# A change to a kernel

A Trainium2 kernel in raw Bass. Each change is traced through the code before it is run; then its result is given, and at the end why.

## The inputs

From the reference program:

~~~python
D_MODEL = 1024
BATCH = 1
SEQ = 256
DEPTH = 4
N_MIXERS = 3
MEM_LEN = 256
BLOCK = 128
ROPE_THETA = 10000.0
NEG = -1e30
LN_EPS = 1e-5
RMS_EPS = 1e-6
A_HEADS = 16
A_KV_HEADS = 4
A_HEAD_DIM = 64
A_WINDOW = 128
LRU_WIDTH = D_MODEL
LRU_BLOCKS = 4
LRU_BLOCK_W = LRU_WIDTH // LRU_BLOCKS
LRU_CONV = 4
LRU_C = 8.0
C_HEADS = 8
C_NOPE = 128
C_ROPE = 64
C_V = 128
C_Q_RANK = 384
C_KV_RANK = 256
X_HEADS = 4
X_HEAD_DIM = D_MODEL // X_HEADS
D_FF = 2816
FFN_CONV = 3
ALPHA = (2.0 * DEPTH) ** 0.25
BETA = (8.0 * DEPTH) ** -0.25
N_A = (DEPTH + 2) // 3
N_B = (DEPTH + 1) // 3
N_C = DEPTH // 3
DEPTH_2 = 2
HEAD_DIM = 64
N_HEADS_TOTAL = D_MODEL // HEAD_DIM
N_MEM_HEADS = 4
N_MIX_HEADS = N_HEADS_TOTAL - N_MEM_HEADS
D_MIX = N_MIX_HEADS * HEAD_DIM
D_MEMQ = N_MEM_HEADS * HEAD_DIM
MEM_TOKENS = 256
CONV_WIDTH = 3
Q_BLOCK = 128
DILATED_BRANCHES = ((128, 1), (512, 4), (2048, 16))
N_MIXERS_2 = 2
N_A_LAYERS = (DEPTH_2 + 1) // 2
N_B_LAYERS = DEPTH_2 // 2
NORM_EPS = 1e-6
def setup_inputs(seed=0):
    out = dict(first_inputs(seed))
    for name, value in second_inputs(seed + 1).items():
        if name != "x":
            out[name + "_2"] = value
    return out
def setup_inputs(seed=0):
    import zlib
    import numpy as np
    out = dict(_drawn_inputs(seed))
    spreads = {}
    factors = {'a_sinks': 4.158,
     'b_conv_b': 6.776,
     'b_b_rgate': 8.0,
     'b_b_igate': 8.0,
     'c_q_norm': 8.0,
     'c_kv_norm': 8.0,
     'f_conv_b': 8.0,
     'norm_mem_2': 4.576,
     'conv_b_2': 2.719}
    for name, (base, spread) in spreads.items():
        noise = np.random.default_rng([zlib.crc32(name.encode()), seed]).standard_normal(out[name].shape)
        drawn = base * np.exp(spread * noise) if base else spread * noise
        out[name] = __import__('jax').numpy.asarray(drawn.astype(out[name].dtype))
    for name, factor in factors.items():
        out[name] = (out[name] * factor).astype(out[name].dtype)
    return out
~~~

## The kernel

This version passes the check below. Parts that the changes do not touch are left out, as marked.

~~~python
from contextlib import ExitStack, contextmanager
import concourse.bass as bass
from concourse import mybir
F32 = mybir.dt.float32
F32R = mybir.dt.float32r
ACT = mybir.ActivationFunctionType
ALU = mybir.AluOpType
AX = mybir.AxisListType.X
P = 128
SEQ = 256
TB = SEQ // P
D = 1024
KT = D // P
# ... lines 14 to 19 left out
FT = FF // P
TAPS = 3
A_HEADS, A_KV, HD = 16, 4, 64
C_HEADS, C_NOPE, C_ROPE, C_V, C_QR, C_KVR = 8, 128, 64, 128, 384, 256
X_HEADS, X_HD = 4, 256
LRU_TAPS, LRU_C = 4, 8.0
MIX_HEADS, MEM_HEADS = 12, 4
D_MIX, D_MEMQ = MIX_HEADS * HD, MEM_HEADS * HD
# ... lines 28 to 30 left out
BANK = 512
class Count:
# ... lines 33 to 35 left out
    def up(self, ins):
        ins.then_inc(self.sem, self.by)
        self.n += 1
        return self.now()
    def now(self):
        return (self, self.n, self.prog.loop is not None)
# ... lines 42 to 46 left out
        self.done = Count(prog, name)
# ... lines 48 to 68 left out
class Program:
# ... lines 70 to 91 left out
    def sbuf(self, name, shape, dt=F32):
        return self.ctx.enter_context(self.nc.sbuf_tensor(name, shape, dt))
class Split:
    def __init__(self, prog, name, tiles):
        self.hi = prog.sbuf(name + "_hi", [P, tiles, SEQ], F32R)
        self.lo = prog.sbuf(name + "_lo", [P, tiles, SEQ], F32R)
        self.ready, self.busy = [[]] * tiles, []
class WeightStream:
# ... lines 100 to 102 left out
        self.hi = prog.sbuf("w_hi", [P, RING, UNIT], F32R)
        self.lo = prog.sbuf("w_lo", [P, RING, UNIT], F32R)
# ... lines 105 to 107 left out
        self.used = Count(prog, "w_used")
# ... lines 109 to 118 left out
    def split(self):
# ... lines 120 to 124 left out
        p.act.wait(self.landed[s].at(v // RING + 1), self.used.at(v - RING + 1))
# ... lines 126 to 135 left out
    def take(self, src):
        u, p = self.next, self.prog
        self.next += 1
        s, (_, k, n) = u % RING, src.shape
        p.sp.wait(self.lo_done.at(u - RING + 1))
        self.landed[s].up(p.nc.sync.dma_start(
            self.raw[:, s, 0:k * n].rearrange("p (k n) -> p k n", k=k), src))
        self.catch_up()
        p.pe.wait(self.lo_done.at(u + 1))
        return [t[:, s, 0:k * n].rearrange("p (k n) -> p k n", k=k) for t in (self.hi, self.lo)]
def product(nc, out, stat, mov, first, last):
    nc.tensor.matmul(out, stat[0], mov[0], start=first, stop=False)
    nc.tensor.matmul(out, stat[0], mov[1], start=False, stop=False)
    return nc.tensor.matmul(out, stat[1], mov[0], start=False, stop=last)
def rows(ap, n=P):
    return ap.rearrange("(k p) n -> p k n", p=n)
class Model:
    def __init__(self, nc, ctx, t, total):
# ... lines 154 to 162 left out
        self.psum = ctx.enter_context(nc.psum_tensor("psum", [P, 8, BANK], F32))
        self.bank_free = [[] for _ in range(8)]
        self.turn = 0
        self.x_tok = p.sbuf("x_tok", [P, TB, D])
        self.n_tok = p.sbuf("n_tok", [P, TB, D])
        self.x_ready, self.n_busy = [], []
        self.normed, self.squared, self.factor = [None] * TB, [None] * TB, [None] * TB
        self.xt = Split(p, "xt", KT)
# ... lines 171 to 179 left out
        self.mask = p.sbuf("mask", [P, P + SEQ])
# ... lines 181 to 184 left out
        self.kt = p.sbuf("kt", [P, KT, SEQ])
        self.v = p.sbuf("v", [P, TB, D])
        self.qrt = p.sbuf("qrt", [P, 4, SEQ])
        self.krt = p.sbuf("krt", [P, SEQ])
        self.e = p.sbuf("e", [P, 2, 2, TB * SEQ])
        self.pt = p.sbuf("pt", [P, 2, 2, TB * SEQ])
        self.tok = p.sbuf("tok", [P, TB, D])
        self.tok_busy = []
# ... lines 193 to 201 left out
        for dst, src in ((self.ident[:], t["c_ident"]), (self.rope_cos[:], rows(t["c_cos"])),
                         (self.rope_sin[:], rows(t["c_sin"]))):
            self.load(dst, src, (), self.const_loads)
        self.consts = self.const_loads.now()
    def load(self, dst, src, after=(), count=None):
        if count is None:
            count = self.loads[self.load_turn % len(self.loads)]
            self.load_turn += 1
            self.pool.wait(count.now())
        self.pool.wait(*after)
        with self.nc.allow_non_contiguous_dma(reason="small parameter"):
            ins = self.nc.gpsimd.dma_start(dst, src)
        return count.up(ins)
    def bank(self, wide=False):
        k = self.turn % 8 if wide else 4 + self.turn % 4
        self.turn += 1
        self.pe.wait(*self.bank_free[k])
        return k
    def params(self):
# ... lines 221 to 223 left out
        batches, self.col = [], {}
# ... lines 225 to 234 left out
        batches.append(("lru", [tile(t["b_conv_w"][0]), tile(t["b_conv_b"]), tile(t["b_b_rgate"]),
                                tile(t["b_b_igate"]), tile(t["b_lambda"]), tile(t["c_q_norm"]),
                                tile(t["c_kv_norm"])]))
        total = sum(a.shape[0] for _, parts in batches for a in parts)
# ... lines 239 to 242 left out
        for j, (name, parts) in enumerate(batches):
            if name is not None:
                self.col[name] = at
# ... lines 246 to 251 left out
        self.par_loaded = self.par_loads.now()
    def turn_params(self):
        for src, r, at in self.par_jobs:
            k = self.bank()
            m = self.pe([self.par_loaded, self.consts],
                        lambda e: e.transpose(self.psum[:, k, 0:r], src, self.ident[0:r, 0:r]))
            m = self.act([m], lambda e: e.copy(self.par[:, at:at + r], self.psum[:, k, 0:r]))
            self.bank_free[k] = [m]
        self.par_ready = m
        self.dve.wait(m)
    def cols(self, name, off, n):
        a = self.col[name] + off
        return self.par[:, a:a + n]
    def split_out(self, dst, tiles, src, after=(), scale=None):
        hi, lo = dst.hi[:, tiles, :], dst.lo[:, tiles, :]
        m = self.act([*after, *dst.busy], lambda e: e.copy(hi, src))
        m2 = self.dve([m], lambda e: e.tensor_tensor(lo, src, hi.bitcast(F32), ALU.subtract))
        for j in range(tiles.start, tiles.stop):
            dst.ready[j] = [m2]
        return m2
    def to_features(self, src, ntiles, dst, tile0, after, gain=None, bias=None):
        banks, marks = {}, {}
        for b in range(TB):
            self.pe.wait(self.consts)
            self.pe.wait(after[b])
            for j in range(ntiles):
                if j % 2 == 0 and b == 0:
                    banks[j] = self.bank()
                k = banks[j - j % 2]
                ins = self.nc.tensor.transpose(
                    self.psum[:, k, (j % 2) * SEQ + b * P:(j % 2) * SEQ + (b + 1) * P], src(b, j), self.ident[:])
                if b == TB - 1 and (j % 2 == 1 or j == ntiles - 1):
                    marks[j - j % 2] = self.pe.done.up(ins)
        scaled = None
        for j, m in marks.items():
            k, nt = banks[j], min(2, ntiles - j)
            out = self.psum[:, k, :].rearrange("p (a n) -> p a n", a=2)
            tiles = slice(tile0 + j, tile0 + j + nt)
            if gain is None:
                self.bank_free[k] = [self.split_out(dst, tiles, out[:, 0:nt, :], [m])]
                continue
            f = self.fresh_turn % 2
            self.fresh_turn += 1
            tmp = self.fresh[:, f]
            m1 = self.act([m, *self.fresh_busy[f]], lambda e: e.activation(
                tmp[:, 0, :], out[:, 0, :], ACT.Identity, scale=gain[:, j:j + 1],
                bias=0.0 if bias is None else bias[:, j:j + 1]))
            if nt == 2:
                g = gain[:, j + 1:j + 2]
                if bias is None:
                    m1 = self.dve([m1], lambda e: e.tensor_scalar(tmp[:, 1, :], out[:, 1, :], g, None, ALU.mult))
                else:
                    m1 = self.dve([m1], lambda e: e.tensor_scalar(
                        tmp[:, 1, :], out[:, 1, :], g, bias[:, j + 1:j + 2], ALU.mult, ALU.add))
            self.bank_free[k] = [m1]
            if scaled is not None:
                self.split_scaled(dst, *scaled)
            scaled = (f, tiles, nt, m1)
        if scaled is not None:
            self.split_scaled(dst, *scaled)
    def split_scaled(self, dst, f, tiles, nt, m):
        self.fresh_busy[f] = [self.split_out(dst, tiles, self.fresh[:, f, 0:nt, :], [m])]
    def rsqrt(self, src, col, eps, after):
        r = self.norm[:, col:col + 2]
        m = self.dve(after, lambda e: e.tensor_scalar(r, src, eps, None, ALU.add))
        return self.pool([m, self.half_neg], lambda e: e.tensor_tensor(r, r, self.eps_pow[:], ALU.pow))
    def feature_out(self, out, unit, x, x0=0):
        hi, lo = unit
        n = hi.shape[1]
        for k in range(n):
            self.pe.wait(x.ready[x0 + k])
# ... lines 323 to 331 stand in the diff
                tb = slice(b * P, (b + 1) * P)
                for k in range(kn):
                    self.pe.wait(x.ready[k0 + k])
                    ins = product(self.nc, outs[b], (x.hi[:, k0 + k, tb], x.lo[:, k0 + k, tb]),
                                  (hi[:, k, :], lo[:, k, :]), k0 + k == 0, k0 + k == ktiles - 1)
            k0 += kn
            m = self.w.used.up(ins)
        x.busy = [m]
        return m
    def project_features(self, w, col0, tiles, dst, x, scale=None):
        j0 = 0
        if w.shape[0] == D:
            ks = [self.bank(), self.bank()]
            units = [self.w.take(rows(w)[:, :, col0 + j * P:col0 + (j + 1) * P]) for j in range(2)]
            for k in range(KT):
                self.pe.wait(x.ready[k])
                for (hi, lo), b in zip(units, ks):
                    ins = product(self.nc, self.psum[:, b, 0:SEQ], (hi[:, k, :], lo[:, k, :]),
                                  (x.hi[:, k, :], x.lo[:, k, :]), k == 0, k == KT - 1)
                    if k == KT - 1:
                        m = self.w.used.up(ins)
                        d = dst[:, ks.index(b), :]
                        if scale is None:
                            m1 = self.act([m], lambda e: e.copy(d, self.psum[:, b, 0:SEQ]))
                        else:
                            m1 = self.act([m], lambda e: e.activation(d, self.psum[:, b, 0:SEQ], ACT.Copy,
                                                                      scale=scale))
                        self.bank_free[b] = [m1]
            j0 = 2
        for j in range(j0, tiles, 2):
            nt = min(2, tiles - j)
            k = self.bank()
            out = self.psum[:, k, :].rearrange("p (a n) -> p a n", a=2)
            for a in range(nt):
                c = col0 + (j + a) * P
                unit = self.w.take(rows(w)[:, :, c:c + P])
                m = self.w.used.up(self.feature_out(out[:, a, :], unit, x))
            d = dst[:, j:j + nt, :]
            if scale is None:
                m1 = self.act([m], lambda e: e.copy(d, out[:, 0:nt, :]))
            else:
                m1 = self.act([m], lambda e: e.activation(d, out[:, 0:nt, :], ACT.Copy, scale=scale))
# ... lines 374 to 385 stand in the diff
        for b in range(TB):
            self.pe.wait(*self.bank_free[2 * b])
        m = self.token_out([self.psum[:, 2 * b, :] for b in range(TB)], half(0), x, KT)
        for b in range(TB):
            self.pe.wait(*self.bank_free[2 * b + 1])
        self.w.hold = self.w.next
        for b in range(TB):
            part_done(b, 0, m)
        units = [self.w.take(src) for src in half(1)]
        for b in range(TB):
            tb = slice(b * P, (b + 1) * P)
            for k in range(KT):
                hi, lo = units[k // 2]
                ins = product(self.nc, self.psum[:, 2 * b + 1, :], (x.hi[:, k, tb], x.lo[:, k, tb]),
                              (hi[:, k % 2, :], lo[:, k % 2, :]), k == 0, k == KT - 1)
                if b == TB - 1 and k % 2 == 1:
                    m = self.w.used.up(ins)
            if b < TB - 1:
                m = self.pe.done.up(ins)
# ... lines 405 to 407 left out
    def rope(self, src, heads, b, dst, after):
        src = src.rearrange("p (h d) -> p h d", d=HD)
        cos = self.rope_cos[:, b, :].unsqueeze(1).broadcast_to([P, heads, HD])
        sin = self.rope_sin[:, b, :].unsqueeze(1).broadcast_to([P, heads, HD])
        swap = self.swap[:, 0:heads * HD].rearrange("p (h d) -> p h d", d=HD)
        h = HD // 2
        self.dve(after, lambda e: e.tensor_tensor(dst, src, cos, ALU.mult))
        self.dve(self.swap_busy, lambda e: e.tensor_tensor(swap[:, :, 0:h], src[:, :, h:HD], sin[:, :, 0:h],
                                                           ALU.mult))
        m = self.dve([], lambda e: e.tensor_tensor(swap[:, :, h:HD], src[:, :, 0:h], sin[:, :, h:HD], ALU.mult))
        done = self.dve([m], lambda e: e.tensor_tensor(dst, dst, swap, ALU.add))
        self.swap_busy = [done]
        return m, done
    def turn_half(self, half, ntiles, dst, done):
        m = self.turn_tokens(lambda b, i: self.tok[:, b, half * BANK + i * P:half * BANK + (i + 1) * P],
                             ntiles, dst, [done])
        self.tok_half_busy[half] = self.tok_busy
        return m
    def rotated(self, w, col, n, half, dst, waiting):
        ks, outs, m = self.project_tokens(w, col, n, self.xt)
        for b in range(TB):
            read, done = self.rope(outs[b], n // HD, b, self.tok[:, b, half * BANK:half * BANK + n].rearrange(
                "p (h d) -> p h d", d=HD), [m, *self.tok_half_busy[half]])
            self.bank_free[ks[b]] = [read]
        if waiting is not None:
            self.turn_half(*waiting)
        return (half, n // P, dst, done)
    def turn_tokens(self, src, ntiles, dst, after):
        for j in range(0, ntiles, 2):
            nt = min(2, ntiles - j)
            k = self.bank()
            out = self.psum[:, k, :].rearrange("p (a n) -> p a n", a=2)
            self.pe.wait(*after)
            for a in range(nt):
                for b in range(TB):
                    ins = self.nc.tensor.transpose(out[:, a, b * P:(b + 1) * P], src(b, j + a), self.ident[:])
            m = self.pe.done.up(ins)
            m1 = self.act([m], lambda e: e.copy(dst[:, j:j + nt, :], out[:, 0:nt, :]))
            self.bank_free[k] = [m1]
        self.tok_busy = [m]
        return m1
    def attend(self, groups, per, score, value, dst, ready, scale=1.0, mask=False, row_add=None,
               sink=None):
        nc = self.nc
        if mask:
            self.dve.wait(*self.mask_in)
            keys = [slice(0, P), slice(P, P + SEQ)]
            turned = [(slice(0, SEQ), 0), (slice(SEQ, SEQ + P), P)]
            width = P + SEQ
        else:
            keys = [slice(b * SEQ, (b + 1) * SEQ) for b in range(TB)]
            turned = [(slice(c * SEQ, (c + 1) * SEQ), 0) for c in range(TB)]
            width = TB * SEQ
        self.pe.wait(*ready)
        pt_busy, e_busy = [[], []], [[], []]
        def scores(g):
            banks = []
            for h in groups[g][0]:
                k = self.bank(wide=True)
                banks.append((k, self.pe.done.up(score(h, lambda b: self.psum[:, k, keys[b]]))))
            return banks
        def exponentials(g, banks):
# ... lines 470 to 474 left out
            for i, (h, (k, m)) in enumerate(zip(heads, banks)):
                src = self.psum[:, k, :]
                if mask:
                    e = self.e[:, s, i, :]
                    if row_add is None:
                        m = self.dve([m], lambda v: v.scalar_tensor_tensor(
                            e[:, 0:width], src[:, 0:width], scale, self.mask[:, 0:width],
                            ALU.mult, ALU.add))
                    else:
                        for b in range(TB):
                            m = self.dve([m], lambda v: v.scalar_tensor_tensor(
                                e[:, keys[b]], src[:, keys[b]], row_add(h, b), self.mask[:, keys[b]],
                                ALU.add, ALU.add))
                    self.bank_free[k] = [m]
# ... lines 489 to 496 left out
            if sink is not None:
                h0 = heads[0] * TB
                m = self.dve([m], lambda v: v.tensor_tensor(mx, mx, sink[:, h0:h0 + n], ALU.max))
            nm_done = m = self.dve([m], lambda v: v.tensor_scalar(
                nm, mx, -(1.0 if mask else scale), None, ALU.mult))
            if sink is not None:
# ... lines 503 to 505 left out
            for i, (src, k) in enumerate(sources):
# ... lines 507 to 527 left out
        def normalise(group):
            s, heads, tiles, sm, rs, after, es = group
            if sink is not None:
                after = self.dve([after], lambda v: v.tensor_tensor(sm, sm, es, ALU.add))
# ... lines 532 to 562 left out
        for g in range(n + 2):
# ... lines 564 to 567 left out
            if out is not None:
                k, tiles, m = out
                nt = tiles.stop - tiles.start
                part = self.psum[:, k, 0:nt * SEQ].rearrange("p (a n) -> p a n", a=nt)
# ... lines 572 to 574 left out
    def norm_sink(self, l, k, last=False):
# ... lines 576 to 582 left out
        def part(b, c, mark):
            cs = slice(c * BANK, (c + 1) * BANK)
            z = self.n_tok[:, b, :]
            if b == TB - 1 and c == 1:
                self.norm_apply(0)
                if last:
                    self.last_x(0)
            m = self.dve([mark, *self.x_ready, *self.n_busy], lambda e: e.scalar_tensor_tensor(
                z[:, cs], self.x_tok[:, b, cs], ALPHA, self.psum[:, 2 * b + c, :], ALU.mult, ALU.add))
            self.bank_free[2 * b + c] = [m]
            m = self.dve([m], lambda e: e.bn_stats(stats[:, b, 6 * c:6 * c + 6], z[:, cs]))
            if c == 1:
                m = self.dve([m], lambda e: e.bn_aggr(mv[:, b, :], stats[:, b, :]))
                r = self.norm[:, 4 + b:5 + b]
                m = self.dve([m], lambda e: e.tensor_scalar(r, mv[:, b, 1:2], LN_EPS, None, ALU.add))
                m = self.pool([m, self.half_neg], lambda e: e.tensor_tensor(r, r, self.eps_pow[:, 0:1], ALU.pow))
                self.normed[b] = (m, z, mv[:, b, 0:1], r)
# ... lines 600 to 606 left out
        done = self.normed[1]
# ... lines 608 to 615 left out
        self.n_busy = [m, pe_read]
# ... lines 617 to 635 left out
    def rms_factor(self, b):
        r = self.norm[:, 20 + b:21 + b]
        part = [self.norm[:, 16 + 2 * b + c:17 + 2 * b + c] for c in range(2)]
# ... lines 639 to 645 left out
    def rms(self, src, width, dst, after, col, busy=()):
        before = self.act.done.now()
        squares = self.e[:].rearrange("p a b n -> p (a b n)")
        for b in range(TB):
            m = self.act([*after, before], lambda e: e.activation(
                squares[:, b * D:b * D + width], src(b), ACT.Square,
                accum_out=self.norm[:, col + b:col + b + 1]))
        m = self.dve([m], lambda e: e.tensor_scalar(
            self.norm[:, col:col + 2], self.norm[:, col:col + 2], 1.0 / width, None, ALU.mult))
        r = self.rsqrt(self.norm[:, col:col + 2], col + 2, RMS_EPS, [m])
        for b in range(TB):
            m = self.dve([r, *busy], lambda e: e.tensor_scalar(
                dst(b), src(b), self.norm[:, col + 2 + b:col + 3 + b], None, ALU.mult))
        return m
# ... lines 660 to 669 left out
    def mem_keys_values(self):
# ... lines 671 to 676 left out
        self.tok_busy = [self.pe.done.now()]
        m = self.project_features(t["mem_w_kv"], 0, KT, self.mem_kt, self.xt)
        for c in range(2):
            ks, outs, m = self.project_tokens(t["mem_w_kv"], D + c * BANK, BANK, self.xt)
# ... lines 681 to 684 left out
    def load_mask(self, name):
        src = self.t[name]
        self.mask_in = [self.load(self.mask[:, 0:P], src[0:P, 0:P], [self.dve.done.now()]),
                        self.load(self.mask[:, P:P + SEQ], src[P:SEQ, :])]
    def sliding_attention(self, j, part_done):
# ... lines 690 to 693 left out
        sink = self.qrt[:, 0, 0:A_HEADS * TB]
        self.dve([m], lambda e: e.tensor_copy(
            sink.rearrange("p (h b) -> p h b", b=TB),
            self.small[:, 4, 0:A_HEADS].unsqueeze(2).broadcast_to([P, A_HEADS, TB])))
        kw = A_KV * HD
        ks, outs, m = self.project_tokens(w, 2 * BANK, kw, self.xt)
        for b in range(TB):
            keys = self.tok[:, b, 0:2 * kw].rearrange("p (h c d) -> p h c d", c=2, d=HD)
            read, done = self.rope(outs[b], A_KV, b, keys[:, :, 0, :], [m, *self.tok_busy])
            done = self.dve([done], lambda e: e.tensor_copy(keys[:, :, 1, :], keys[:, :, 0, :]))
            self.bank_free[ks[b]] = [read]
        self.tok_half_busy = [[], self.tok_busy]
        waiting = (0, A_KV, self.kt[:, 0:A_KV, :], done)
        for c in range(2):
            waiting = self.rotated(w, c * BANK, BANK, 1 - c, self.qt[:, 4 * c:4 * c + 4, :], waiting)
        ks, outs, m = self.project_tokens(w, 2 * BANK + kw, kw, self.xt)
        for b in range(TB):
            m1 = self.act([m], lambda e: e.copy(self.v[:, b, 0:kw], outs[b]))
            self.bank_free[ks[b]] = [m1]
        m = self.turn_half(*waiting)
        self.tok_busy = [self.pe.done.now()]
        def score(h, out):
            p0, n = (h % 2) * HD, h // (A_HEADS // A_KV)
            for b in range(TB):
                o = out(b)
                ins = nc.tensor.matmul(o, self.qt[p0:p0 + HD, h // 2, b * P:(b + 1) * P],
                                       self.kt[p0:p0 + HD, n, 0:o.shape[1]], start=True, stop=True)
# ... lines 721 to 724 left out
        self.attend([([2 * g, 2 * g + 1], slice(g, g + 1)) for g in range(A_HEADS // 2)], 2,
                    score, value, self.xt, [m, m1], HD ** -0.5, mask=True, sink=sink)
        self.out_project(t["a_w_o"][j], self.xt, part_done)
    def recurrent_block(self, part_done):
        t, nc = self.t, self.nc
        w, lru = t["b_w_in"][0], lambda off, n=1: self.cols("lru", off, n)
        conv_b, b_r, b_i, lam = (LRU_TAPS * KT + q * KT for q in range(4))
        gate, u = self.qt, self.kt
# ... lines 733 to 735 left out
        lm = lru(lam, KT)
# ... lines 737 to 740 left out
        m = self.dve([m, self.dve.done.now()], lambda e: e.tensor_tensor(sp, sp, pos, ALU.add))
        m = self.dve([m], lambda e: e.tensor_scalar(pos, sp, LRU_C, None, ALU.mult))
        lam_done = self.dve([m], lambda e: e.tensor_scalar(neg, sp, -LRU_C, None, ALU.mult))
        for j in range(2 * KT):
            k = self.bank()
            out = self.psum[:, k, 0:SEQ]
            unit = self.w.take(rows(w)[:, :, j * P:(j + 1) * P])
            m = self.w.used.up(self.feature_out(out, unit, self.xt))
            if j < KT:
                m = self.act([m], lambda e: e.activation(gate[:, j, :], out, ACT.Gelu_apprx_tanh))
            else:
                i = j - KT
                tap = lambda q: lru(q * KT + i)
                m = self.act([m], lambda e: e.activation(u[:, i, :], out, ACT.Identity,
                                                         scale=tap(LRU_TAPS - 1), bias=lru(conv_b + i)))
# ... lines 756 to 759 left out
            self.bank_free[k] = [m]
        self.xt.busy = [self.w.used.now()]
        self.split_out(self.xt, slice(0, KT), u[:], [m])
        th = self.pt[:].rearrange("p a b (c n) -> p (a b c) n", n=SEQ)
        gates = {}
        for half in range(2):
            for name, dst, bias in (("b_w_rgate", r, b_r), ("b_w_igate", ig, b_i)):
                wg = t[name][0].rearrange("h (k p) n -> p (h k) n", p=P)
                hi, lo = self.w.take(wg[:, 4 * half:4 * half + 4, :])
                for blk in range(2):
                    k = self.bank()
                    out = self.psum[:, k, :].rearrange("p (a n) -> p a n", a=2)
                    for a in range(2):
                        for q in range(2):
                            kt = 4 * half + 2 * blk + q
                            self.pe.wait(self.xt.ready[kt])
                            cs = slice(a * P, (a + 1) * P)
                            ins = product(nc, out[:, a, :], (hi[:, 2 * blk + q, cs], lo[:, 2 * blk + q, cs]),
                                          (self.xt.hi[:, kt, :], self.xt.lo[:, kt, :]), q == 0, q == 1)
                    m = self.w.used.up(ins) if blk == 1 else self.pe.done.up(ins)
                    for a in range(2):
                        jt = 4 * half + 2 * blk + a
                        m1 = self.act([m], lambda e: e.activation(dst[:, jt, :], out[:, a, :], ACT.Sigmoid,
                                                                  bias=lru(bias + jt)))
                    self.bank_free[k] = [m1]
            gates[half] = m1
        self.xt.busy = [self.w.used.now()]
# ... lines 787 to 789 left out
        halves = [slice(0, KT // 2), slice(KT // 2, KT)]
# ... lines 791 to 798 left out
        roots = [self.act([m], lambda e: e.activation(th[:, h, :], th[:, h, :], ACT.Sqrt, scale=2.0))
                 for h, m in zip(halves, roots)]
        for h, m in zip(halves, roots):
            m = self.dve([m], lambda e: e.tensor_tensor(th[:, h, :], th[:, h, :], ig[:, h, :], ALU.mult))
            for j in range(h.start, h.stop):
                m1 = self.dve([m, ma], lambda e: e.tensor_tensor_scan(u[:, j, :], r[:, j, :], th[:, j, :], 0.0,
                                                                      ALU.mult, ALU.add))
            for q in range(h.start, h.stop, 2):
                qs = slice(q, q + 2)
                m = self.dve([m1], lambda e: e.tensor_tensor(u[:, qs, :], u[:, qs, :], gate[:, qs, :], ALU.mult))
                self.split_out(self.xt, qs, u[:, qs, :], [m])
        self.out_project(t["b_w_o"][0], self.xt, part_done)
# ... lines 811 to 839 stand in the diff
            kf, k = self.bank(), self.bank()
            flat = self.psum[:, kf, :].rearrange("p (a n) -> p a n", a=2)
            out = self.psum[:, k, :].rearrange("p (b n) -> p b n", b=TB)
            for a in range(2):
                h = 2 * g + a
                hi, lo = self.w.take(wq[:, :, h * hw:(h + 1) * hw])
                self.feature_out(flat[:, a, :], (hi[:, :, 0:C_NOPE], lo[:, :, 0:C_NOPE]), self.xt)
                for b in range(TB):
                    tb = slice(b * P, (b + 1) * P)
                    for q in range(3):
                        ins = product(nc, out[:, b, a * C_ROPE:(a + 1) * C_ROPE],
                                      (self.xt.hi[:, q, tb], self.xt.lo[:, q, tb]),
                                      (hi[:, q, C_NOPE:hw], lo[:, q, C_NOPE:hw]), q == 0, q == 2)
                m = self.w.used.up(ins)
            m1 = self.act([m], lambda e: e.copy(self.qt[:, 2 * g:2 * g + 2, :], flat))
            self.bank_free[kf] = [m1]
            qr = self.tok[:, :, g * P:(g + 1) * P]
            for b in range(TB):
# ... lines 858 to 888 stand in the diff
            for b in range(TB):
                tb = slice(b * P, (b + 1) * P)
                o = out(b)
                n = o.shape[1]
                nc.tensor.matmul(o, self.qt[:, h, tb], self.kt[:, h, 0:n], start=True, stop=False)
                ins = nc.tensor.matmul(o, self.qrt[p0:p0 + C_ROPE, h // 2, tb],
                                       self.krt[p0:p0 + C_ROPE, 0:n], start=False, stop=True)
# ... lines 896 to 902 stand in the diff
        m = self.project_features(t["x_w_q"][l], 0, KT, self.qt, self.xt)
        per_head = X_HD // P
        def score(h, out):
            for b in range(TB):
                for q in range(per_head):
                    ins = nc.tensor.matmul(out(b), self.qt[:, per_head * h + q, b * P:(b + 1) * P],
                                           self.mem_kt[:, per_head * h + q, :],
                                           start=q == 0, stop=q == per_head - 1)
            return ins
        def value(h):
            return [(q, 0, P, (lambda q: lambda c: self.mem_v[:, c, h * X_HD + q * P:h * X_HD + (q + 1) * P])(q))
                    for q in range(per_head)]
        self.attend([([h], slice(per_head * h, per_head * (h + 1))) for h in range(X_HEADS)], 1,
                    score, value, self.xt, [m, self.mem_ready], X_HD ** -0.5)
        self.out_project(t["x_w_o"][l], self.xt, part_done)
    def seed_accumulators(self):
        for k in range(4):
            self.pe.wait(self.zeros_done, *self.bank_free[k])
            self.nc.tensor.matmul(self.psum[:, k, :], self.zeros[:, 0:P], self.zeros[:], start=True,
                                  stop=False, skip_group_check=True)
    def feed_forward(self, up, down, params, silu_half):
        nc, w, psum = self.nc, self.w, self.psum
        up, down = rows(up), rows(down)
        c0 = self.col[params]
        conv, act_out = self.qt, self.kt
        hid = self.hid
# ... lines 929 to 933 left out
        def conv_tile(m, i):
            s = m % 2
            off = (lambda q: slice(c0 + q, c0 + q + 1)) if i is None else \
                  (lambda q: bass.ds(i * 2 + (c0 + q), 1))
            col = (lambda q: self.par[:, off(q)])
            out = psum[:, slot_bank[s], :].rearrange("p (a n) -> p a n", a=2)
            if m < 2:
                self.pe.wait(*self.bank_free[slot_bank[s]])
            else:
                self.pe.wait(V.at(v0 + VT * (m - 2) + 4))
            if m == 0:
                out = [out[:, 0, :], psum[:, banks[1], 0:SEQ]]
                self.pe.wait(*self.bank_free[banks[1]])
                units = [w.take(up[:, :, half * FT * P:half * FT * P + P]) for half in range(2)]
                for k in range(KT):
                    self.pe.wait(self.xt.ready[k])
                    for half, (hi, lo) in enumerate(units):
                        ins = product(nc, out[half], (hi[:, k, :], lo[:, k, :]),
                                      (self.xt.hi[:, k, :], self.xt.lo[:, k, :]), k == 0, k == KT - 1)
                        if k == KT - 1:
                            made = w.used.up(ins)
            else:
                out = [out[:, 0, :], out[:, 1, :]]
                for half in range(2):
                    c = slice((half * FT + m) * P, (half * FT + m + 1) * P) if i is None else \
                        bass.ds(i * (2 * P) + (half * FT + m) * P, P)
                    unit = w.take(up[:, :, c])
                    made = w.used.up(self.feature_out(out[half], unit, self.xt))
# ... lines 962 to 965 left out
            for half in range(2):
                t = half * FT + m
                base = self.act([], lambda e: e.activation(
                    conv[:, 2 * s + half, :], out[half], ACT.Identity,
                    scale=col((TAPS - 1) * 2 * FT + t), bias=col(TAPS * 2 * FT + t)))
            self.dve.wait(base)
            order = (silu_half, 1 - silu_half)
            for d in range(1, TAPS):
                for half in order:
                    t = half * FT + m
                    cv = conv[:, 2 * s + half, :]
                    self.dve([V.at(V.n - 1)] if d > 1 else [], lambda e: e.scalar_tensor_tensor(
                        cv[:, d:SEQ], out[half][:, 0:SEQ - d], col((TAPS - 1 - d) * 2 * FT + t),
                        cv[:, d:SEQ], ALU.mult, ALU.add))
            conv_done = V.now()
# ... lines 981 to 984 left out
            hi, lo = hid.hi[:, s, :], hid.lo[:, s, :]
            mh = self.act([mp, *freed], lambda e: e.copy(hi, prod))
            self.dve([mh], lambda e: e.tensor_tensor(lo, prod, hi.bitcast(F32), ALU.subtract))
        def down_tile(m, i):
            s = m % 2
            rowsel = slice(m, m + 1) if i is None else bass.ds(i * 2 + m, 1)
            hi, lo = w.take(down[:, rowsel, :])
            self.pe.wait(V.at(v0 + VT * (m + 1)))
            for b in range(TB):
                for c in range(2):
                    ins = down_part(s, (hi, lo), b, c, False)
            return w.used.up(ins)
        def down_part(s, unit, b, c, last):
            cs, tb = slice(c * BANK, (c + 1) * BANK), slice(b * P, (b + 1) * P)
            stat = (hid.hi[:, s, tb], hid.lo[:, s, tb])
            for x, y in ((0, 0), (0, 1), (1, 0)):
                ins = nc.tensor.matmul(psum[:, 2 * b + c, :], stat[x], unit[y][:, 0, cs], start=False,
# ... lines 1002 to 1015 left out
        units = [w.take(down[:, m:m + 1, :]) for m in (FT - 2, FT - 1)]
        marks = []
        for b in range(TB):
            for c in range(2):
                for m in (FT - 2, FT - 1):
                    self.pe.wait(V.at(v0 + VT * (m + 1)))
                    ins = down_part(m % 2, units[m - FT + 2], b, c, m == FT - 1)
                    if b == TB - 1 and c == 1:
                        marks.append(w.used.up(ins))
# ... lines 1025 to 1028 left out
        self.xt.busy = [marks[-1][-1]]
# ... lines 1030 to 1035 left out
        self.n_busy = [self.pe.done.now()]
# ... lines 1037 to 1047 left out
    def second_memory_norm(self):
        m = self.load(self.tok[:], rows(self.t["mem_2"]), [*self.tok_busy])
        tok = lambda b: self.tok[:, b, :]
# ... lines 1051 to 1054 left out
        self.tok_busy = [self.pe.done.now()]
    def second_memory(self, l):
        w = self.t["w_mem_kv_2"][l]
        self.project_features(w, 0, D_MEMQ // P, self.mem_kt, self.xt)
        ks, outs, m = self.project_tokens(w, D_MEMQ, D_MEMQ, self.xt)
# ... lines 1060 to 1078 left out
    def values_2(self, w, col0):
        for c, n in ((0, BANK), (BANK, D_MIX - BANK)):
            ks, outs, m = self.project_tokens(w, col0 + c, n, self.xt)
# ... lines 1082 to 1085 left out
    def forgetting_attention(self):
# ... lines 1087 to 1094 left out
        self.project_features(w, 0, tiles, self.qt, self.xt, scale=HD ** -0.5)
        self.project_features(w, D_MIX, tiles, self.kt, self.xt)
        self.values_2(w, 2 * D_MIX)
        ks, outs, m = self.project_tokens(w, 3 * D_MIX, MIX_HEADS, self.xt)
        z, ab, s, w8, neg, lf = (self.small[:, q, :] for q in (0, 1, 2, 3, 5, 6))
        H = MIX_HEADS
        for b in range(TB):
            m = self.dve([m, l1], lambda e: e.tensor_tensor(z[:, b * H:(b + 1) * H], outs[b],
                                                            self.small[:, 4, 0:H], ALU.add))
            self.bank_free[ks[b]] = [m]
        m = self.dve([m], lambda e: e.scalar_tensor_tensor(ab, z, -1.0, z, ALU.mult, ALU.max))
        m1 = self.dve([], lambda e: e.tensor_scalar(neg, z, 0.0, None, ALU.min))
# ... lines 1107 to 1109 left out
        m2 = self.project_features(w, 3 * D_MIX + H, D_MEMQ // P, self.qrt, self.xt)
        k = self.bank()
        self.pe.wait(m, l0, one)
        out = self.psum[:, k, 0:2 * H]
        nc.tensor.matmul(out[:, 0:H], tri, lf[:, 0:H], start=True, stop=True)
        nc.tensor.matmul(out[:, H:2 * H], tri, lf[:, H:2 * H], start=True, stop=False)
        m = self.pe.done.up(nc.tensor.matmul(out[:, H:2 * H], ones, lf[:, 0:H], start=False, stop=True))
        csum = self.norm[:, 8:8 + 2 * H]
        m3 = self.dve([m], lambda e: e.tensor_copy(csum, out))
        neg_c = self.tok[:, :, 0:P]
        mz = self.dve([*self.tok_busy], lambda e: e.memset(neg_c, 0.0))
# ... lines 1121 to 1124 left out
        self.bank_free[k] = [m3]
        m = self.turn_tokens(lambda b, i: neg_c[:, b, :], 1, self.krt[:].unsqueeze(1), [m4])
        def minus_c(h, p0, out):
            return nc.tensor.matmul(out, self.ident[p0:p0 + HD, p0 + h:p0 + h + 1].broadcast_to([HD, P]),
                                    self.krt[p0:p0 + HD, 0:out.shape[1]], start=False, stop=True)
        self.small_attention(MIX_HEADS, self.qt, self.kt, self.v, 0, [m, m2], mask=True, extra=minus_c,
                             row_add=lambda h, b: csum[:, b * H + h:b * H + h + 1])
        self.row_busy = [self.pe.done.now()]
    def dilated_attention(self):
# ... lines 1134 to 1137 left out
        self.tok_half_busy = [self.tok_busy, self.tok_busy]
        for part, dst in ((0, self.qt), (1, self.kt)):
            for c, n in ((0, BANK), (BANK, D_MIX - BANK)):
                waiting = self.rotated(w, part * D_MIX + c, n, half, dst[:, c // P:(c + n) // P, :], waiting)
# ... lines 1142 to 1144 left out
        m = self.project_features(w, 3 * D_MIX, D_MEMQ // P, self.qrt, self.xt)
        self.small_attention(MIX_HEADS, self.qt, self.kt, self.v, 0, [m], scale=HD ** -0.5, mask=True)
    def build(self):
        t, p = self.t, self.p
        self.hid = Split(p, "hid", 2)
        self.mem_keys_values()
        self.turn_params()
        self.to_features(lambda b, j: self.x_tok[:, b, j * P:(j + 1) * P], KT, self.xt, 0, self.x_ready * 2)
        self.x_ready.append(self.pe.done.now())
# ... lines 1154 to 1175 left out
        for l in range(DEPTH_2):
            self.second_memory(l)
            self.norm_to_features(self.cols("norms_2", l * KT, KT))
# ... lines 1179 to 1182 left out
            self.small_attention(MEM_HEADS, self.qrt, self.mem_kt, self.mem_v, D_MIX // P,
# ... lines 1184 to 1186 left out
            self.norm_to_features(self.cols("norms_2", (2 * DEPTH_2 + l) * KT, KT))
# ... lines 1188 to 1198 left out
        for b in range(TB):
            z = self.n_tok[:, b, :]
            m = self.dve([self.normed[b], gain], lambda e: e.tensor_tensor(z, z, self.gain_row[:], ALU.mult))
            self.sp.wait(m)
            self.stores.up(self.nc.sync.dma_start(self.t["out"][b * P:(b + 1) * P, :], z))
        self.sp.wait(self.stores.now())
        self.units = self.w.next
def two_stacks_kernel(nc, tensors, total_units):
    with ExitStack() as ctx:
        t = dict(tensors)
        for name in ("x", "mem", "mem_2", "out"):
            t[name] = t[name].rearrange("a s d -> (a s) d")
        model = Model(nc, ctx, t, total_units)
        model.build()
        return model.units
_INS = ["x", "mem", "a_w_qkv", "a_sinks", "a_w_o", "b_w_in", "b_conv_w", "b_conv_b", "b_w_rgate",
        "b_b_rgate", "b_w_igate", "b_b_igate", "b_lambda", "b_w_o", "c_w_down", "c_q_norm", "c_kv_norm",
        "c_w_uq", "c_w_ukv", "c_w_o", "mem_w_kv", "x_w_q", "x_w_o", "f_w_up", "f_conv_w", "f_conv_b",
        "f_w_down", "ln_g", "ln_b", "mem_2", "norm_mix_2", "norm_mem_2", "norm_ffn_2", "w_in_fox_2",
        "b_forget_2", "w_in_dil_2", "w_mem_kv_2", "w_out_2", "w_up_2", "conv_w_2", "conv_b_2",
        "w_down_2", "norm_final_2"]
UNITS = 635
def shape_constants():
    import numpy as np
    f = np.float32
    i, j = np.arange(SEQ)[:, None], np.arange(SEQ)[None, :]
    d = i - j
    inv = (f(1.0) / (f(10000.0) ** (np.arange(0, HD, 2, dtype=f) / f(HD)))).astype(f)
    ang = np.arange(SEQ, dtype=f)[:, None] * inv[None, :]
    cos, sin = np.cos(ang).astype(f), np.sin(ang).astype(f)
    neg = f(-1e30)
    count = ((d >= 0) & (d <= 128)).astype(int) + ((d >= 0) & (d % 4 == 0)) + ((d >= 0) & (d % 16 == 0))
    return {
        "c_ident": np.eye(P, dtype=f),
        "c_triangle": np.triu(np.ones((P, P), dtype=f)),
        "c_cos": np.concatenate([cos, cos], 1),
# ... lines 1235 to 1239 left out
def kernel(**inputs):
# ... lines 1241 to 1252 left out
    two_stacks_kernel(nc, tensors, UNITS)
    r = _run(nc, [arrays], core_ids=[0])
    return r.results[0]["out_0_dram"]
~~~

## The check

Each version is built for the chip and then run in the instruction-level simulator with its race detector on. The run must end, and the outputs must be finite and agree with the reference within bounds. A version can fail by a data race, a semaphore race, a deadlock, NaN or inf, wrong values, a read of memory that it has not written, or a refusal by the build. The simulator fills memory that was never written with NaN and refuses most reads of bytes that still belong to an earlier tile.

## Change 1, to the kernel above

~~~diff
--- before.py
+++ after.py
@@ -323,9 +323,11 @@
             ins = product(self.nc, out, (hi[:, k, :], lo[:, k, :]),
                           (x.hi[:, x0 + k, :], x.lo[:, x0 + k, :]), k == 0, k == n - 1)
         return ins
-    def token_out(self, outs, units, x, ktiles):
+    def token_out(self, outs, units, x, ktiles, between=None):
         k0 = 0
-        for src in units:
+        for u, src in enumerate(units):
+            if between is not None and u == between[0]:
+                between[1]()
             hi, lo = self.w.take(src)
             kn = hi.shape[1]
             for b in range(TB):
@@ -374,12 +376,12 @@
             self.bank_free[k] = [m1]
         x.busy = [m]
         return m1
-    def project_tokens(self, w, col0, n, x):
+    def project_tokens(self, w, col0, n, x, between=None):
         kn = 2 if n > 256 else 4 if n > P else KT
         ks = [self.bank() for _ in range(TB)]
         outs = [self.psum[:, k, 0:n] for k in ks]
         units = [rows(w)[:, j:j + kn, col0:col0 + n] for j in range(0, KT, kn)]
-        m = self.token_out(outs, units, x, KT)
+        m = self.token_out(outs, units, x, KT, between)
         return ks, outs, m
     def out_project(self, w, x, part_done):
         half = lambda c: [rows(w)[:, j:j + 2, c * BANK:(c + 1) * BANK] for j in range(0, KT, 2)]
@@ -811,29 +813,56 @@
     def latent_attention(self, part_done):
         t, nc = self.t, self.nc
         self.load_mask("c_mask_causal")
-        w = rows(t["c_w_down"][0])
-        width = C_QR + C_KVR + C_ROPE
-        for col, n in ((0, 512), (512, width - 512)):
-            ks, outs, m = self.project_tokens(t["c_w_down"][0], col, n, self.xt)
-            for b in range(TB):
-                m1 = self.act([m, *self.tok_busy], lambda e: e.copy(self.tok[:, b, col:col + n], outs[b]))
-                self.bank_free[ks[b]] = [m1]
-        self.tok_busy = []
+        c_kv = C_KVR + C_ROPE
+        ks, outs, m = self.project_tokens(t["c_w_down"][0], C_QR, c_kv, self.xt)
+        for b in range(TB):
+            kv_in = self.act([m, *self.tok_busy], lambda e: e.copy(self.tok[:, b, C_QR:C_QR + c_kv], outs[b]))
+            self.bank_free[ks[b]] = [kv_in]
         off = LRU_TAPS * KT + 4 * KT
         lat = lambda c0, n: (lambda b: self.tok[:, b, c0:c0 + n])
         dst = lambda c0, n: (lambda b: self.n_tok[:, b, c0:c0 + n])
-        m = self.rms(lat(0, C_QR), C_QR, dst(0, C_QR), [m1], 8, self.n_busy)
-        m = self.rms(lat(C_QR, C_KVR), C_KVR, dst(C_QR, C_KVR), [m1], 12)
-        self.to_features(lambda b, j: self.n_tok[:, b, j * P:(j + 1) * P], 3, self.xt, 0, [m, m],
-                         self.cols("lru", off, 3))
-        self.to_features(lambda b, j: self.n_tok[:, b, C_QR + j * P:C_QR + (j + 1) * P], 2, self.xt, 3, [m, m],
-                         self.cols("lru", off + 3, 2))
-        self.n_busy = [*self.n_busy, self.pe.done.now()]
+        kv_normed = self.rms(lat(C_QR, C_KVR), C_KVR, dst(C_QR, C_KVR), [kv_in], 12, self.n_busy)
         kr = self.tok[:, :, 768:896].rearrange("p b (c d) -> p b c d", c=2)
         for b in range(TB):
-            _, done = self.rope(self.tok[:, b, C_QR + C_KVR:width], 1, b, kr[:, b, 0:1, :], [m1])
+            _, done = self.rope(self.tok[:, b, C_QR + C_KVR:C_QR + c_kv], 1, b, kr[:, b, 0:1, :], [kv_in])
             done = self.dve([done], lambda e: e.tensor_copy(kr[:, b, 1, :], kr[:, b, 0, :]))
-        self.turn_tokens(lambda b, i: self.tok[:, b, 768:896], 1, self.krt[:].unsqueeze(1), [done])
+        def turn_latent():
+            self.to_features(lambda b, j: self.n_tok[:, b, C_QR + j * P:C_QR + (j + 1) * P], 2, self.hid, 0,
+                             [kv_normed] * 2, self.cols("lru", off + 3, 2))
+            self.turn_tokens(lambda b, i: self.tok[:, b, 768:896], 1, self.krt[:].unsqueeze(1), [done])
+        ks, outs, m = self.project_tokens(t["c_w_down"][0], 0, C_QR, self.xt, (3, turn_latent))
+        for b in range(TB):
+            q_in = self.act([m, *self.tok_busy], lambda e: e.copy(self.tok[:, b, 0:C_QR], outs[b]))
+            self.bank_free[ks[b]] = [q_in]
+        q_normed = self.rms(lat(0, C_QR), C_QR, dst(0, C_QR), [q_in], 8)
+        kvw = C_NOPE + C_V
+        wkv = rows(t["c_w_ukv"][0])
+        for g in range(C_HEADS // 2):
+            if g == C_HEADS // 2 - 1:
+                self.to_features(lambda b, j: self.n_tok[:, b, j * P:(j + 1) * P], 3, self.xt, 0,
+                                 [q_normed] * 2, self.cols("lru", off, 3))
+                self.n_busy = [*self.n_busy, self.pe.done.now()]
+            hi, lo = self.w.take(wkv[:, :, g * 2 * kvw:(g + 1) * 2 * kvw])
+            k = self.bank()
+            out = self.psum[:, k, :].rearrange("p (a n) -> p a n", a=2)
+            for a in range(2):
+                cs = slice(a * kvw, a * kvw + C_NOPE)
+                ins = self.feature_out(out[:, a, :], (hi[:, :, cs], lo[:, :, cs]), self.hid)
+            m = self.pe.done.up(ins)
+            m1 = self.act([m], lambda e: e.copy(self.kt[:, 2 * g:2 * g + 2, :], out))
+            self.bank_free[k] = [m1]
+            k = self.bank()
+            out = self.psum[:, k, :].rearrange("p (b n) -> p b n", b=TB)
+            part = lambda a, q: a[:, q, :].rearrange("p (h d) -> p h d", h=2)[:, :, C_NOPE:kvw]
+            for b in range(TB):
+                tb = slice(b * P, (b + 1) * P)
+                for q in range(2):
+                    ins = product(nc, out[:, b, :].rearrange("p (h d) -> p h d", h=2),
+                                  (self.hid.hi[:, q, tb], self.hid.lo[:, q, tb]),
+                                  (part(hi, q), part(lo, q)), q == 0, q == 1)
+            m = self.w.used.up(ins)
+            v_done = self.act([m], lambda e: e.copy(self.v[:, :, g * 2 * C_V:(g + 1) * 2 * C_V], out))
+            self.bank_free[k] = [v_done]
         hw = C_NOPE + C_ROPE
         wq = rows(t["c_w_uq"][0])
         for g in range(C_HEADS // 2):
@@ -858,31 +887,7 @@
                 read, done = self.rope(out[:, b, 0:P], 2, b, qr[:, b, :].rearrange("p (h d) -> p h d", h=2),
                                        [m])
             self.bank_free[k] = [read]
-        self.turn_tokens(lambda b, i: self.tok[:, b, i * P:(i + 1) * P], C_HEADS // 2, self.qrt, [done])
-        kvw = C_NOPE + C_V
-        wkv = rows(t["c_w_ukv"][0])
-        for g in range(C_HEADS // 2):
-            hi, lo = self.w.take(wkv[:, :, g * 2 * kvw:(g + 1) * 2 * kvw])
-            k = self.bank()
-            out = self.psum[:, k, :].rearrange("p (a n) -> p a n", a=2)
-            for a in range(2):
-                cs = slice(a * kvw, a * kvw + C_NOPE)
-                ins = self.feature_out(out[:, a, :], (hi[:, :, cs], lo[:, :, cs]), self.xt, 3)
-            m = self.pe.done.up(ins)
-            m1 = self.act([m], lambda e: e.copy(self.kt[:, 2 * g:2 * g + 2, :], out))
-            self.bank_free[k] = [m1]
-            k = self.bank()
-            out = self.psum[:, k, :].rearrange("p (b n) -> p b n", b=TB)
-            part = lambda a, q: a[:, q, :].rearrange("p (h d) -> p h d", h=2)[:, :, C_NOPE:kvw]
-            for b in range(TB):
-                tb = slice(b * P, (b + 1) * P)
-                for q in range(2):
-                    ins = product(nc, out[:, b, :].rearrange("p (h d) -> p h d", h=2),
-                                  (self.xt.hi[:, 3 + q, tb], self.xt.lo[:, 3 + q, tb]),
-                                  (part(hi, q), part(lo, q)), q == 0, q == 1)
-            m = self.w.used.up(ins)
-            m1 = self.act([m], lambda e: e.copy(self.v[:, :, g * 2 * C_V:(g + 1) * 2 * C_V], out))
-            self.bank_free[k] = [m1]
+        m1 = self.turn_tokens(lambda b, i: self.tok[:, b, i * P:(i + 1) * P], C_HEADS // 2, self.qrt, [done])
         self.xt.busy = [m]
         def score(h, out):
             p0 = (h % 2) * C_ROPE
@@ -896,7 +901,7 @@
             return ins
         self.attend([([2 * g, 2 * g + 1], slice(2 * g, 2 * g + 2)) for g in range(C_HEADS // 2)], 2, score,
                     lambda h: [(h % 2, 0, C_V, lambda c: self.v[:, c, h * C_V:(h + 1) * C_V])],
-                    self.xt, [m1], (C_NOPE + C_ROPE) ** -0.5, mask=True)
+                    self.xt, [m1, v_done], (C_NOPE + C_ROPE) ** -0.5, mask=True)
         self.out_project(t["c_w_o"][0], self.xt, part_done)
     def cross_attention(self, l, part_done):
         t, nc = self.t, self.nc
~~~

### Trace

1. Hunks in order.
   - `token_out` gains `between`, a pair of unit index and callback, run before that unit's `take`.
   - `project_tokens` passes it on.
   - `latent_attention` splits the down projection into columns 384..703 (n=320) and then 0..383 (n=384). It normalises the KV latents first and turns them into `self.hid` tiles 0–1 inside the callback. The `wkv` loop moves ahead of the `wq` loop, and the query latents are turned into `xt` tiles 0–2 at g=3. Touched: `tok`, `n_tok`, `e`, `norm`, `krt`, `kt`, `v`, `hid`, banks 4–7, `w_used`, `lo_done` and the weight ring.
   - The old `wkv` loop on `xt` tiles 3–4 goes; `m1` now comes from `turn_tokens`.
   - `attend` gets `[m1, v_done]`.

2. PSUM banks. `bank()` gives `4 + self.turn % 4`. The query `project_tokens` holds two banks across units 0..3. At u=3, `turn_latent` calls `to_features` with ntiles=2, which takes one bank (j=0 only), and `turn_tokens` with ntiles=1, which takes one more. Four consecutive turns are four different banks, so the two open accumulations in `ks` are not hit by the transposes. The next `bank()` returns to `ks[0]`, where `self.bank_free[ks[b]] = [q_in]` is set before the `wkv` loop asks.

3. `hid` as a new operand. Who writes it before the first read? `split_out` writes `hid.hi` and `hid.lo` for tiles 0–1 and sets `dst.ready[j] = [m2]`; `feature_out` then does `self.pe.wait(x.ready[x0 + k])` for k=0,1. The value products follow on PE after those waits. Could ACT overwrite `hid` while an earlier feed-forward still reads it? The ACT write waits on the transpose mark `m`, which PE raises after all earlier matmuls; the Trainium skill's TensorE page says matmuls start and complete in program order. The shapes match: `Split(p, "hid", 2)` has two tiles and SEQ columns.

4. `tok`. `kv_in` waits on the old `tok_busy` and writes 384..703. `kr` writes 768..895 after `kv_in`, so that wait carries over. `turn_tokens` replaces `tok_busy` with its own mark, and `q_in` waits on the new one; ACT had already waited on the old one. Query RoPE writes 0..511 on DVE at g=0..3. Columns 384..511 still held KV latents: DVE read them in the first `rms`, whose mark `kv_normed` PE waited on before the products whose mark `[m]` the query RoPE waits on, and ACT's Square read them before that `rms` went on through `[m]`. Nothing is left open.

5. `n_tok` and `e`. The second `rms` passes no `busy` and writes 0..383. DVE already passed `self.n_busy` in the KV `rms`, and waits on an in-order queue persist. The norm columns are 8..11 and 12..15, disjoint. Squares in `e` are rewritten under `before`. `self.n_busy` is extended with a PE mark raised after both sets of transposes.

6. `xt`. At g=3, `split_out` into `xt` waits on `dst.busy`, which `token_out` set to its last `w.used` mark. The `wkv` matmuls no longer read `xt`. After the `wq` loop, `self.xt.busy = [m]` holds the last `m = self.w.used.up(ins)`. That covers the tile 0–2 reads.

7. `attend`. `m1` is the last ACT copy into `qrt`; it comes after the copies into `qt`, `kt`, `v` and `krt` on the same engine. `v_done` is redundant but harmless.

8. Does `used` still rise once per unit? In the `wkv` loop the key half uses `self.pe.done.up(ins)` and the value half `self.w.used.up(ins)`: one per `take`. In `token_out` there is one per unit. Sizes are 2*320=640 and 2*384=768 elements, below the 1024 already used for 2x512.

9. How many units are taken in all? `kn = 2 if n > 256 else 4 if n > P else KT`.
   - Before: n=512 gives 4 units and n=192 gives kn=4, hence 2: total 6.
   - After: n=320 gives 4 and n=384 gives 4: total 8.
   - `wq` stays at 8, `wkv` at 4, the output projection at 8.

   So latent attention rises from 26 to 28.

10. Is that total fixed anywhere? `UNITS = 635` goes in as `two_stacks_kernel(nc, tensors, UNITS)` and on to `Model(nc, ctx, t, total_units)`. Count of the passing code:
   - memory keys and values 8+8=16;
   - two sliding layers 2*(2+8+2+8)=40;
   - recurrent 16+4+8=28;
   - latent 26;
   - four cross attentions 4*16=64;
   - six feed-forwards with FT=22, 6*(44+22)=396;
   - second memory 2*4=8;
   - forgetting 6+6+6+1+2+8=29;
   - dilated 12+6+2+8=28.

   The sum is 635 exactly. After the change it is 637, and no hunk alters `UNITS`.

11. What does a short total do? The body of `catch_up` and the use of `total` are left out, so the cap itself is not visible. What is visible: `split` works on its own index `v`, with `p.act.wait(self.landed[s].at(v // RING + 1), self.used.at(v - RING + 1))`, separate from `take`'s `u`. `take` calls `self.catch_up()` and then `p.pe.wait(self.lo_done.at(u + 1))`. A stream that splits ahead of its takes needs an end, and the only number supplied is 635.

12. The last trips under that reading. The second stack's last feed-forward ends with `units = [w.take(down[:, m:m + 1, :]) for m in (FT - 2, FT - 1)]`, now u=635 and u=636. PE waits for `lo_done` at 636 and 637. Splits with v=0..634 raise it to 635 only. PE would stop there; the final norm depends on those matmuls and the stores on the norm, so the run does not end.

13. Weighing. Buffer and bank orderings all close; the riskiest new access, ACT writing `hid`, is closed by the transpose mark `m`. The remaining fault is the weight-unit total, 637 taken against 635 declared. If the total bounds splitting, as its exact match suggests, a hang on the last two units is expected on every schedule. The doubt is that the bounding line is left out. The forecast is a deadlock.

Verdict before the run: it deadlocks (chance of passing: 24 in 100).

### Result

The version deadlocked.

~~~text
DeadlockException: Deadlock detected!
simulate(): machine quiescent with 17 timeline(s) still parked — deadlock:
  core 0 I-16765: parked on SemWait { wait: SyncWait { sync_type: semaphore, id: 112, ant_name: Some("w_lo_done"), wait_mode: sem_ge_imm, wait_value: Some(636), wait_reg: None }, receive_overhead_ns: 12 }
  core 0 I-16795: parked on SemWait { wait: SyncWait { sync_type: semaphore, id: 100, ant_name: Some("pe_done"), wait_mode: sem_ge_imm, wait_value: Some(380), wait_reg: None }, receive_overhead_ns: 7 }
  core 0 I-16797: parked on SemWait { wait: SyncWait { sync_type: semaphore, id: 102, ant_name: Some("dve_done"), wait_mode: sem_ge_imm, wait_value: Some(1996), wait_reg: None }, receive_overhead_ns: 4 }
  core 0 I-16808: parked on SemWait { wait: SyncWait { sync_type: semaphore, id: 102, ant_name: Some("dve_done"), wait_mode: sem_ge_imm, wait_value: Some(1999), wait_reg: None }, receive_overhead_ns: 35 }
[cut]
~~~

## Trying a fix

Steps 9 to 12 found this fault. The message parks on `w_lo_done` at 636, which is `self.lo_done.at(u + 1)` for u=635, the first unit beyond the declared 635. The `pe_done` and `dve_done` waits follow from it; the list is cut. `UNITS` has to equal the 637 takes.

~~~diff
--- before.py
+++ after.py
@@ -1223,5 +1223,5 @@
         "b_forget_2", "w_in_dil_2", "w_mem_kv_2", "w_out_2", "w_up_2", "conv_w_2", "conv_b_2",
         "w_down_2", "norm_final_2"]
-UNITS = 635
+UNITS = 637
 def shape_constants():
     import numpy as np
~~~

With 637 declared, splits likely run to v=636 and `lo_done` reaches 637, so both last takes are served. The takes recount to 637: 4 plus 4 in the down projection against 4 plus 2 before. The deadlock came at the very end, so the new `hid`, `tok` and bank orderings had already run without a reported race. What remains is a wrong value in the output comparison or a race not yet reported. Chance of passing: 88 in 100.

The patched version passed the check.

The run confirms that 637 units suffice in the simulator with its race detector on; the patched version was not run on a chip. Whether the total has to equal 637 exactly, as the try says, was not tested. The patch cures the fault and gives up no overlap and no part of the change. The code shows no better place: `self.units = self.w.next` only reports the takes afterwards.

## Why change 1 failed

The rule comes from the code: the weight stream is built for a declared number of units, `two_stacks_kernel(nc, tensors, UNITS)`, and every `take` needs its unit split. Before the change the takes matched the constant exactly. A chip would be harmed too: the increment is absent from the program itself, and the Trainium skill's page on debugging hangs lists unsatisfiable semaphore waits as a cause. That was not run.

The trace in hindsight. The forecast of the trace was right. Steps 9 and 10 decided it and hold.

Steps 10 to 12 rested partly on left-out lines, among them the first stack's layer loop, the middle of the feed-forward, the dilated layer's value projection, the second stack's output projections, and the cap in `split`. The parked wait and the passing run together settle the doubt named in step 13. The patched version differs from the failing one only in the constant, so the simulator found no fault in the orderings that steps 2 to 8 closed.

To carry over. When a change can alter how many weight units are taken, for example by regrouping a projection's columns, in a kernel that declares the total as a constant, recount the units and check that the constant equals the sum.
